# A change to a kernel

A Trainium2 kernel in raw Bass. Each change is traced through the code before it is run; then its result is given, and at the end why.

## The inputs

From the reference program:

~~~python
D_MODEL = 1024
BATCH = 1
SEQ = 256
DEPTH = 2
HEAD_DIM = 64
H_FOX = 4
H_DIFF = 4
H_STICK = 4
DIFF_V_DIM = 2 * HEAD_DIM
W_FOX = H_FOX * HEAD_DIM
W_DIFF_QK = 2 * H_DIFF * HEAD_DIM
W_DIFF = H_DIFF * DIFF_V_DIM
W_STICK = H_STICK * HEAD_DIM
N_BRANCH = 3
ROPE_THETA = 500000.0
ROPE_DIM = HEAD_DIM // 4
D_FF = 2816
CONV_WIDTH = 3
Q_BLOCK = 128
NORM_EPS = 1e-6
SPLITS = (W_FOX, W_FOX, W_FOX, W_DIFF_QK, W_DIFF_QK, W_DIFF, W_STICK, W_STICK, W_STICK, H_FOX, N_BRANCH * D_MODEL)
N_IN = 3 * W_FOX + 2 * W_DIFF_QK + W_DIFF + 3 * W_STICK + H_FOX + N_BRANCH * D_MODEL
kernel_name = "hybrid_fox_diff_stickbreaking_convffn"
_drawn_inputs = setup_inputs
def setup_inputs(seed: int = 0) -> dict:
    key = jax.random.key(seed)
    ks = jax.random.split(key, 20)
    f32 = jnp.float32
    nrm = lambda k, shp, s: jax.random.normal(k, shp, f32) * s
    return {
        'x': nrm(ks[0], (BATCH, SEQ, D_MODEL), 1.0),
        'attn_norm_g': 1.0 + nrm(ks[1], (DEPTH, D_MODEL), 0.02),
        'w_in': nrm(ks[2], (DEPTH, D_MODEL, N_IN), D_MODEL ** -0.5),
        'forget_bias': 2.0 + nrm(ks[3], (DEPTH, H_FOX), 0.5),
        'lam_q1': nrm(ks[4], (DEPTH, HEAD_DIM), 0.1),
        'lam_k1': nrm(ks[5], (DEPTH, HEAD_DIM), 0.1),
        'lam_q2': nrm(ks[6], (DEPTH, HEAD_DIM), 0.1),
        'lam_k2': nrm(ks[7], (DEPTH, HEAD_DIM), 0.1),
        'diff_subln_g': 1.0 + nrm(ks[8], (DEPTH, DIFF_V_DIM), 0.02),
        'w_br_fox': nrm(ks[9], (DEPTH, W_FOX, D_MODEL), W_FOX ** -0.5),
        'w_br_diff': nrm(ks[10], (DEPTH, W_DIFF, D_MODEL), W_DIFF ** -0.5),
        'w_br_stick': nrm(ks[11], (DEPTH, W_STICK, D_MODEL), W_STICK ** -0.5),
        'w_out': nrm(ks[12], (DEPTH, D_MODEL, D_MODEL), D_MODEL ** -0.5),
        'ffn_norm_g': 1.0 + nrm(ks[13], (DEPTH, D_MODEL), 0.02),
        'w_up': nrm(ks[14], (DEPTH, D_MODEL, 2 * D_FF), D_MODEL ** -0.5),
        'conv_w': nrm(ks[15], (DEPTH, CONV_WIDTH, 2 * D_FF), CONV_WIDTH ** -0.5),
        'conv_b': nrm(ks[16], (DEPTH, 2 * D_FF), 0.02),
        'w_down': nrm(ks[17], (DEPTH, D_FF, D_MODEL), D_FF ** -0.5),
        'final_norm_g': 1.0 + nrm(ks[18], (D_MODEL,), 0.02),
    }
def setup_inputs(seed=0):
    import zlib
    import numpy as np
    out = dict(_drawn_inputs(seed))
    spreads = {}
    factors = {'diff_subln_g': 5.201, 'ffn_norm_g': 2.912, 'conv_b': 2.925, 'final_norm_g': 2.908}
    for name, (base, spread) in spreads.items():
        noise = np.random.default_rng([zlib.crc32(name.encode()), seed]).standard_normal(out[name].shape)
        drawn = base * np.exp(spread * noise) if base else spread * noise
        out[name] = __import__('jax').numpy.asarray(drawn.astype(out[name].dtype))
    for name, factor in factors.items():
        out[name] = (out[name] * factor).astype(out[name].dtype)
    return out
~~~

## The kernel

This version passes the check below. Parts that the changes do not touch are left out, as marked.

~~~python
import math
import concourse.bass as bass
import numpy as np
from concourse import mybir
F32 = mybir.dt.float32
F32R = mybir.dt.float32r
BF16 = mybir.dt.bfloat16
I32 = mybir.dt.int32
ALU = mybir.AluOpType
ACT = mybir.ActivationFunctionType
AX = mybir.AxisListType
P = 128
D = 1024
S = 256
DEPTH = 2
HD = 64
MT = S // P
KC = D // P
COLS = 512
PIECE = 2 * COLS
RING = 6
QKV = 3072
QKV_BLOCKS = QKV // COLS
GATE_BLOCKS = 3 * D // COLS
OUT_BLOCKS = D // COLS
D_FF = 2816
STEPS = D_FF // (2 * P)
PER_BLOCK = 4
P_GATES = PER_BLOCK * QKV_BLOCKS
P_BRANCH = P_GATES + PER_BLOCK * GATE_BLOCKS
P_OUT = P_BRANCH + PER_BLOCK * OUT_BLOCKS
P_FFN = P_OUT + PER_BLOCK * OUT_BLOCKS
PIECES = P_FFN + 6 * STEPS
H_AT = KC // 2
HALVES = QKV_BLOCKS + GATE_BLOCKS + OUT_BLOCKS
EPS = 1e-6
NEG = -1e30
READ_AT_START = 6
UNITS = 8
STICK, FOX, DIFF = 0, 256, 1536
V_STICK, V_FOX, V_DIFF = 1024, 1280, 2560
G_ATTN, G_FFN, WF, FBIAS, SUBLN, NOW = 0, 8, 16, 48, 52, 180
CONV = NOW
PARAMS = CONV + 16 * STEPS
LAMS = 4 * HD
O_STICK, O_DIFF, O_FOX = 0, 256, 768
LAM_INIT = [0.8 - 0.6 * math.exp(-0.3 * l) for l in range(DEPTH)]
QUARTERS = [(0, 0), (0, 1), (1, 0), (1, 1), (0, 2), (0, 3), (1, 2), (1, 3)]
TICKS = 8 * 3
D0, D1, SB, FX = range(4)
UNIT_TICKS = [(2, 4, 8, 10), (7, 9, 13, 15), (11, 13, 17, 20), (15, 17, 21, 23)]
SUBLN_TICK = 18
IN_TURN = 2 * 4 + 2 + 3 + 10
SOFT = {D0: 0, D1: 1, FX: 2}
TURNS = {D0: 0, D1: 1, FX: 2}
SPLIT_TICKS = [3, 5, 7, 9, 11, 13, 15, 17, 19, 21, 23, 24]
class Tally:
    def __init__(self, sem):
        self.sem, self.base, self.n = sem, 0, 0
    def link(self, eng, ins):
        ins.then_inc(self.sem, 1)
        self.n += 1
        eng.wait_ge(self.sem, self.base + self.n)
    def enter(self, i, per_turn):
        kept = (self.base, self.n)
        self.base, self.n = self.base + self.n + i * per_turn, 0
        return kept
    def leave(self, kept, turns, per_turn):
        assert self.n == per_turn, (self.n, per_turn)
        self.base, self.n = kept[0], kept[1] + turns * per_turn
def build(nc, x_in, stream, params, lam_rows, rope_in, g_final, out):
    def sb(name, shape, dt=F32):
        return nc.alloc_sbuf_tensor(name, shape, dt)
    def sem(name):
        return nc.alloc_semaphore(name)
# ... lines 76 to 81 left out
    b_hi = sb("b_hi", [P, KC, S], F32R)
    b_lo = sb("b_lo", [P, KC, S], F32R)
# ... lines 84 to 87 left out
    all_params = sb("all_params", [P, DEPTH, PARAMS])
# ... lines 89 to 92 left out
    rope = sb("rope", [P, 2, 64])
# ... lines 94 to 105 left out
    lam_in = sb("lam_in", [P, DEPTH, LAMS])
# ... lines 107 to 123 left out
    ps = [nc.alloc_psum_tensor(f"bank{b}", [P, COLS], F32) for b in range(8)]
    QK_BANK, OUT_BANK = 2, 7
    QKV_BANKS = ((0, 1), (6, 7), (4, 5))
    ATTN_BANKS, FFN_BANKS = (2, 3, 4, 5), (6, 7, 4, 5)
    O_BANKS, MIXED_BANKS = (2, 3, 4, 7), (0, 1, 4, 5)
    def score_bank(unit, c):
        return ps[3 + 2 * (unit % 2) + c]
# ... lines 131 to 133 left out
    split_done = sem("split_done")
    piece_used = sem("piece_used")
    x_loaded = [sem(f"x_loaded{j}") for j in range(2)]
    params_loaded = sem("params_loaded")
    g_loaded = sem("g_loaded")
    consts_ready = sem("consts_ready")
    lam_sums = sem("lam_sums")
# ... lines 141 to 205 left out
    def pair(hi_lo, i):
        return hi_lo[:, 2 * i:2 * i + 2, :].rearrange("p k t -> p (k t)")
    def gate_cols(m, j):
        return gates[:, m, :].rearrange("p (b n) -> p b n", b=3)[:, :, j * COLS:(j + 1) * COLS]
    def diagonals(tile):
        return tile.rearrange("p (b n) -> p b n", b=3)[:, 0:3:2, :]
    block = nc.Block()
    block.__enter__()
    @block.sync
    def _(sp):
        for j in range(2):
            sp.dma_start(x[:, :, j * COLS:(j + 1) * COLS],
                         x_in.rearrange("(m p) n -> p m n", p=P)[:, :, j * COLS:(j + 1) * COLS]) \
                .then_inc(x_loaded[j], 16)
        def load(l, n, slot, free):
            sp.wait_ge(split_done, free)
            sp.dma_start(raw[:, slot, :], stream[bass.ds(l * PIECES + n, 1)].rearrange("a p n -> (a p) n")) \
                .then_inc(raw_landed[slot], 16)
        with sp.Fori(0, DEPTH) as l:
            for k in range(RING):
                load(l, k, k, l * PIECES + RING + min(k + 1 - PIECES % RING, 0))
            with sp.Fori(1, PIECES // RING) as r:
                for k in range(RING):
                    load(l, r * RING + k, k, l * PIECES + r * RING + k + 1)
            for k in range(PIECES % RING):
                n = PIECES - PIECES % RING + k
                load(l, n, k, l * PIECES + n + 1)
        sp.wait_ge(mix_added, 4 * DEPTH)
        sp.dma_start(g_fin, g_final.partition_broadcast(P)).then_inc(g_loaded, 16)
        for m in range(MT):
            sp.wait_ge(y_ready[m], 1)
            sp.dma_start(out[m * P:(m + 1) * P, :], rows[:, m, :]).then_inc(y_stored, 16)
        sp.wait_ge(y_stored, 16 * MT)
    @block.gpsimd
    def _(pool):
        g = nc.gpsimd
        pool_step.link(pool, g.memset(ident[:], 0.0))
        def cut(tile, op, fill, row, col):
            return g.affine_select(out=tile, in_=tile, pattern=[[col, P]], compare_op=op, fill=fill,
                                   base=0, channel_multiplier=row)
# ... lines 246 to 260 left out
        def stage(u, unit, q_col):
            pool.wait_ge(unit_turned, unit + 1)
            dst = staged[:, u % 2, :].rearrange("p (a m n) -> p a m n", a=2, m=MT)
            for a in range(2):
                ins = g.tensor_copy(dst[:, a], qkv[:, :, bass.ds(q_col + a * COLS, P)])
            return ins
        def rotate(u):
            t = staged[:, u % 2, :].rearrange("p (g n) -> p g n", n=HD)
            t1, t2 = t[:, :, 0:8], t[:, :, 8:16]
            cos, sin = (rope[:, i, :].rearrange("p (g n) -> p g n", n=8) for i in range(2))
            p = [rope_tmp[:, i, :].rearrange("p (g n) -> p g n", n=8) for i in range(4)]
            g.tensor_tensor(p[0], t1, cos, ALU.mult)
            g.tensor_tensor(p[1], t2, sin, ALU.mult)
            g.tensor_tensor(p[2], t2, cos, ALU.mult)
            pool_step.link(pool, g.tensor_tensor(p[3], t1, sin, ALU.mult))
            g.tensor_tensor(t1, p[0], p[1], ALU.subtract)
            return g.tensor_tensor(t2, p[2], p[3], ALU.add)
        rope_tmp = sb("rope_tmp", [P, 4, 64])
        def keep_later(tile):
            d = diagonals(tile)
            return g.tensor_tensor(d, d, later[:].unsqueeze(1).broadcast_to([P, 2, P]), ALU.mult)
        def attention_turn(l, i):
            unit = UNITS * l + 4 * i
            pool.wait_ge(block_read, READ_AT_START + 2 * ((QKV_BLOCKS + GATE_BLOCKS) * l + QKV_BLOCKS))
            for u in (D0, D1):
                pool_step.link(pool, stage(u, unit + u, DIFF + 2 * P * i + P * u))
                rotate(u).then_inc(unit_staged, 1)
            stage(SB, unit + SB, STICK + P * i).then_inc(unit_staged, 1)
            stage(FX, unit + FX, FOX + P * i).then_inc(unit_staged, 1)
            for c in range(2):
                pool.wait_ge(stick_softplus, 4 * l + 2 * i + c + 1)
                keep_later(prob_t[:, 0, c, :]).then_inc(stick_masked, 1)
        def merge(l, j, m):
            pool.wait_ge(branch_read, 12 * l + 6 * j + 3 * m + 3)
            stick, diff, fox = gated[m]
            pool_step.link(pool, g.tensor_tensor(stick, stick, diff, ALU.add))
            g.tensor_tensor(rows[:, m, j * COLS:(j + 1) * COLS], stick, fox, ALU.add).then_inc(mixed_ready, 1)
        def step_taps(l, s, par):
            pool.wait_ge(conv_done, 2 * (l * STEPS + s) + 2)
            g.tensor_copy(taps[:, par, :], all_params[:, bass.ds(l, 1), bass.ds(s * 16 + CONV, 16)]
                          .rearrange("p a n -> p (a n)")).then_inc(taps_ready, 1)
        pool.wait_ge(params_loaded, 16 * 3)
        with pool.Fori(0, DEPTH) as l:
            per_layer = 2 * 4 + MT * OUT_BLOCKS
            kept = pool_step.enter(l, per_layer)
            g.tensor_copy(now[:], all_params[:, bass.ds(l, 1), 0:NOW].rearrange("p a n -> p (a n)")) \
                .then_inc(now_ready, 1)
            with pool.Fori(0, 2) as i:
                kept_turn = pool_step.enter(i, 4)
                attention_turn(l, i)
                pool_step.leave(kept_turn, 2, 4)
            for j in range(OUT_BLOCKS):
                for m in range(MT):
                    merge(l, j, m)
            pool.wait_ge(norm_lo, 4 * (2 * l + 2))
            step_taps(l, 0, 0)
            with pool.Fori(0, 4) as i:
                for k in range(2):
# ... lines 319 to 321 left out
            pool_step.leave(kept, DEPTH, per_layer)
        pool.wait_ge(g_loaded, 16)
        for j in range(2):
            cols = slice(j * COLS, (j + 1) * COLS)
            pool.wait_ge(x_ready, 4 * DEPTH + 2 * j + 2)
            for m in range(MT):
                ins = g.tensor_tensor(rows[:, m, cols], x[:, m, cols], g_fin[:, cols], ALU.mult)
        ins.then_inc(xg_ready, 1)
    @block.scalar
    def _(act):
        a = nc.scalar
        def round_piece(l, n, slot, r, free=None):
            act.wait_ge(raw_landed[slot], 16 * (l * landed_uses[slot] + r + 1))
            act.wait_ge(piece_used, l * PIECES + n + 1 if free is None else free)
            a.activation(w_hi[:, slot, :], raw[:, slot, :], ACT.Copy).then_inc(hi_ready, 1)
        def first_piece(l, k):
            before = PIECES - PIECES % RING + k - (0 if k < PIECES % RING else RING)
            round_piece(l, k, k, 0, free=RING + l * PIECES - (PIECES - before - 1))
        def ahead(l, used, i=0, per=0):
            n = used + RING
            if n < PIECES:
                round_piece(l, n + i * per, n % RING, n // RING + i * (per // RING))
        def norm_stats(j, ready, value):
            act.wait_ge(ready, value)
            for m in range(MT):
                last = a.activation(unused[j][:, m * COLS:(m + 1) * COLS], x[:, m, j * COLS:(j + 1) * COLS], ACT.Square,
                                    accum_out=norm[:, 0, MT * j + m:MT * j + m + 1])
            last.then_inc(squares_ready, 1)
        def norm_round(n, i, banks, dst, gain):
            act.wait_ge(x_turned, 4 * n + i + 1)
            for k in range(2):
                kc = 2 * i + k
                ins = a.activation(dst[:, kc, :], ps[banks[i]][:, k * S:(k + 1) * S], ACT.Copy,
                                   scale=now[:, gain + kc:gain + kc + 1])
            ins.then_inc(norm_hi, 1)
        def read_block(l, b, m, bank, piece, dst, factor):
            if m == 0:
                act.wait_ge(half_ready, HALVES * l + b + 1)
            else:
                act.wait_ge(piece_used, RING + PIECES * l + piece + PER_BLOCK)
            a.activation(dst, ps[bank][:], ACT.Copy, scale=r_tok[:, factor + m:factor + m + 1]).then_inc(block_read, 1)
        def read_turned(unit, u):
            act.wait_ge(unit_turned, 2 + unit + 1)
            a.activation(turned[:, u % 2, :], ps[QK_BANK][:], ACT.Copy).then_inc(turned_ready, 1)
        def softmax_exp(l, i, u, c):
            k = 6 * l + 3 * i + SOFT[u]
            act.wait_ge(max_ready, 2 * k + c + 1)
            sc = score_bank(u, c)
            for q, (lo, hi) in enumerate(((0, P), (P, 3 * P))):
                col = 2 * c + q
                ins = a.activation(prob[:, u % 2, c, lo:hi], sc[:, lo:hi], ACT.Exp,
                                   bias=stats[:, u % 2, 0, col:col + 1],
                                   accum_out=stats[:, u % 2, 1, col:col + 1])
            ins.then_inc(exps_done, 1)
        def read_prob(k, u, c):
            act.wait_ge(prob_turned, k + 1)
            a.activation(prob_t[:, u % 2, c, :], score_bank(u, c)[:, 0:384], ACT.Copy).then_inc(prob_t_ready, 1)
        def read_out(unit, col):
            act.wait_ge(unit_done, unit + 1)
            a.activation(o_all[:, :, bass.ds(col, P)], ps[OUT_BANK][:, 0:2 * P].rearrange("p (m n) -> p m n", m=MT),
                         ACT.Copy).then_inc(out_read, 1)
        def stick_log(l, i, c):
            act.wait_ge(scores_ready, 2 * (UNITS * l + 4 * i + SB) + c + 1)
            t = prob[:, 0, c, :]
            act_step.link(act, a.activation(t, score_bank(0, c)[:, 0:384], ACT.Abs))
            act_step.link(act, a.activation(t, t, ACT.Exp, scale=-1.0))
            a.activation(t, t, ACT.Ln, bias=1.0).then_inc(stick_logs, 1)
        def stick_exp(l, i, c):
            act.wait_ge(stick_sums, 4 * l + 2 * i + c + 1)
            a.activation(prob[:, 0, c, :], score_bank(0, c)[:, 0:384], ACT.Exp).then_inc(stick_exps, 1)
        def round_pair(ready, value, bank, dst, i, done):
            act.wait_ge(ready, value)
            a.activation(pair(dst, i), ps[bank][:], ACT.Copy).then_inc(done, 1)
        def conv_begin(l, s, par, p):
            act.wait_ge(up_read, 4 + 2 * (STEPS * l + s) + p + 1)
            if p == 0:
                act.wait_ge(taps_ready, STEPS * l + s + 1)
            for g in range(2):
                c = 4 * (2 * p + g)
                ins = a.activation(conv[:, par, p, g, :], hidden[:, p, g, :], ACT.Identity,
                                   scale=taps[:, par, c + 2:c + 3], bias=taps[:, par, c + 3:c + 4])
            ins.then_inc(conv_begun, 1)
        def gate_tanh(l, s, par, p):
            act.wait_ge(conv_done, 4 + 2 * (STEPS * l + s) + p + 1)
            a.activation(squash[:, par, p, :], conv[:, par, p, 0, :], ACT.Tanh, scale=0.5).then_inc(tanh_done, 1)
        def round_h(l, s, par, p):
            act.wait_ge(h_ready, 2 * (STEPS * l + s) + p + 1)
            a.activation(a_hi[:, H_AT + 2 * par + p, :], conv[:, par, p, 0, :], ACT.Copy).then_inc(h_hi, 1)
        def finish_step(l, s, par, j):
            if j == 0:
                gate_tanh(l, s, par, 1)
            if j == 1:
                round_h(l, s, par, 0)
            if j == 2:
                round_h(l, s, par, 1)
        def mlp_step(l, s, par, used):
            first, i, per, count = used
            for j in range(6):
                if j < count:
                    ahead(l, first + j, i, per)
                if count == 6:
                    finish_step(l, s - 1, 1 - par, j)
                if j == 3:
                    conv_begin(l, s, par, 0)
                if j == 4:
                    conv_begin(l, s, par, 1)
                if j == 5:
                    gate_tanh(l, s, par, 0)
        act.dma_start(all_params[:], params).then_inc(params_loaded, 16)
        act.dma_start(rope[:], rope_in).then_inc(params_loaded, 16)
        act.dma_start(lam_in[:], lam_rows.partition_broadcast(P)).then_inc(params_loaded, 16)
        act.sem_inc(block_read, READ_AT_START)
        with act.Fori(0, DEPTH) as l:
            per_layer = 2 + 2 * 4
# ... lines 436 to 446 left out
            first_piece(l, 3)
            norm_stats(1, x_ready, 4 * l + 4)
            first_piece(l, 4)
            first_piece(l, 5)
            a.preload_act_table_set("natural_log_exp_and_others")
            act.wait_ge(r_ready, n1 + 1)
            with act.Fori(0, 2) as i:
                for b in range(3):
                    B = 3 * i + b
                    for j in range(PER_BLOCK):
                        ahead(l, PER_BLOCK * b + j, i, 3 * PER_BLOCK)
                        if j >= 2:
                            m = j - 2
                            read_block(l, B, m, QKV_BANKS[b][m], PER_BLOCK * B, qkv[:, m, bass.ds(B * COLS, COLS)],
# ... lines 461 to 469 left out
            with act.Fori(0, 2) as i:
                kept_turn = act_step.enter(i, 4)
                unit = UNITS * l + 4 * i
                for tick in range(TICKS + 1):
# ... lines 474 to 492 left out
                    if tick % 8 in (6, 0) and tick:
                        b, m = (tick - 1) // 8, int(tick % 8 == 0)
                        B = QKV_BLOCKS + 3 * i + b
                        read_block(l, B, m, m, PER_BLOCK * B, gates[:, m, bass.ds((3 * i + b) * COLS, COLS)], 0)
                    for j in range(3 * PER_BLOCK):
                        if SPLIT_TICKS[j] == tick:
                            ahead(l, P_GATES + j, i, 3 * PER_BLOCK)
                act_step.leave(kept_turn, 2, 4)
            for i in range(4):
                round_pair(o_turned, 4 * l + i + 1, O_BANKS[i], b_hi, i, o_hi)
            a.preload_act_table_set("exp_and_others")
            for j in range(OUT_BLOCKS):
                for m in range(MT):
                    g = gate_cols(m, j)
# ... lines 507 to 527 left out
            ahead(l, P_OUT + 7)
            act.wait_ge(r_spread, l + 1)
            a.activation(r_row[:], ps[6][:, 0:S], ACT.Copy).then_inc(r_row_ready, 1)
            mlp_step(l, 0, 0, (P_FFN, 0, 0, 4))
            with act.Fori(0, 4) as i:
                for k in range(2):
                    mlp_step(l, 2 * i + k + 1, (k + 1) % 2, (P_FFN + 4 + 6 * k, i, 12, 6))
            for s in (STEPS - 2, STEPS - 1):
                mlp_step(l, s, s % 2, (P_FFN + 4 + 6 * (s - 1), 0, 0, 6))
            for j in range(3):
                finish_step(l, STEPS - 1, (STEPS - 1) % 2, j)
            act_step.leave(kept, DEPTH, per_layer)
        norm_stats(0, x_ready, 4 * DEPTH + 2)
        norm_stats(1, x_ready, 4 * DEPTH + 4)
# ... lines 542 to 545 left out
    def _(dve):
        v = nc.vector
        def rest(l, n, slot):
            dve.wait_ge(hi_ready, l * PIECES + n + 1)
            v.tensor_tensor(w_lo[:, slot, :], raw[:, slot, :], w_hi[:, slot, :].bitcast(F32), ALU.subtract) \
                .then_inc(split_done, 1)
        def ahead(l, used, i=0, per=0):
            n = used + RING
            if n < PIECES:
                rest(l, n + i * per, n % RING)
        def inverse_root(cols):
            mean, y, t = norm[:, 1, 0:cols], norm[:, 2, 0:cols], norm[:, 3, 0:cols]
            dve_step.link(dve, v.tensor_scalar(y.bitcast(I32), mean.bitcast(I32), -0.5, float(0x5F3759DF),
                                               ALU.mult, ALU.add))
            for _ in range(3):
                dve_step.link(dve, v.tensor_tensor(t, y, mean, ALU.mult))
                dve_step.link(dve, v.scalar_tensor_tensor(out=t, in0=t, scalar=-0.5, in1=y, op0=ALU.mult, op1=ALU.mult))
                last = v.scalar_tensor_tensor(out=y, in0=t, scalar=1.5, in1=y, op0=ALU.add, op1=ALU.mult)
                if _ < 2:
                    dve_step.link(dve, last)
            return last
        def norm_factor(n):
            dve.wait_ge(squares_ready, 2 * n + 2)
            mean = norm[:, 1, 0:MT]
            dve_step.link(dve, v.tensor_tensor(mean, norm[:, 0, 0:MT], norm[:, 0, MT:2 * MT], ALU.add))
            dve_step.link(dve, v.tensor_scalar(mean, mean, 1.0 / D, EPS, ALU.mult, ALU.add))
            return inverse_root(MT)
        def keep_factor(n):
            dve_step.link(dve, norm_factor(n))
            v.tensor_copy(r_tok[:, 0:MT], norm[:, 2, 0:MT])
            v.tensor_scalar(r_tok[:, MT:2 * MT], norm[:, 2, 0:MT], HD ** -0.5, None, ALU.mult).then_inc(r_ready, 1)
        def norm_rest(n, i, banks, hi, lo, gain):
            dve.wait_ge(norm_hi, 4 * n + i + 1)
            for k in range(2):
                kc = 2 * i + k
                ins = v.scalar_tensor_tensor(out=lo[:, kc, :], in0=ps[banks[i]][:, k * S:(k + 1) * S],
                                             scalar=now[:, gain + kc:gain + kc + 1],
                                             in1=hi[:, kc, :].bitcast(F32), op0=ALU.mult, op1=ALU.subtract)
            ins.then_inc(norm_lo, 1)
        def rest_pair(ready, value, bank, hi, lo, i, done):
            dve.wait_ge(ready, value)
            v.tensor_tensor(pair(lo, i), ps[bank][:], pair(hi, i).bitcast(F32), ALU.subtract).then_inc(done, 1)
        def decays(l, i):
            dve.wait_ge(logf_ready, l + 1)
            for c in range(2):
                head = 2 * i + c
                v.tensor_scalar(decay[:, c, 0:2 * P], tri_ones[:], logf[:, 2, bass.ds(head, 1)], None, ALU.mult)
                ins = v.tensor_scalar(decay[:, c, 2 * P:3 * P], tri_ones[:, 0:P], logf[:, 2, bass.ds(head + 4, 1)],
                                      None, ALU.mult)
            ins.then_inc(decay_ready, 1)
        def softmax_max(l, i, u, c):
            dve.wait_ge(scores_ready, 2 * (UNITS * l + 4 * i + u) + c + 1)
            sc = score_bank(u, c)
            for q, (lo, hi) in enumerate(((0, P), (P, 3 * P))):
                col = 2 * c + q
                ins = v.tensor_reduce(stats[:, u % 2, 0, col:col + 1], sc[:, lo:hi], AX.X, ALU.max, negate=True)
            ins.then_inc(max_ready, 1)
# ... lines 603 to 621 left out
        def subln_square(l, i):
            dve.wait_ge(out_read, UNITS * l + 4 * i + D1 + 1)
            both = o_all[:, :, bass.ds(O_DIFF + 2 * P * i, 2 * P)]
            dve_step.link(dve, v.tensor_tensor(square, both, both, ALU.mult))
            dve_step.link(dve, v.tensor_reduce(norm[:, 0, :].rearrange("p (m h) -> p m h", m=MT),
                                               square.rearrange("p m (h n) -> p m h n", h=2), AX.X, ALU.add))
        def subln_scale(l, i):
            dve_step.link(dve, v.tensor_scalar(norm[:, 1, :], norm[:, 0, :], 1.0 / (2 * HD), EPS, ALU.mult, ALU.add))
            dve_step.link(dve, inverse_root(4))
            for m in range(MT):
                for h in range(2):
                    o = o_all[:, m, bass.ds(O_DIFF + 2 * P * i + P * h, P)]
                    ins = v.scalar_tensor_tensor(out=o, in0=o, scalar=norm[:, 2, 2 * m + h:2 * m + h + 1],
                                                 in1=now[:, SUBLN:SUBLN + P], op0=ALU.mult, op1=ALU.mult)
            ins.then_inc(diff_ready, 1)
        def softplus(l, i, c):
            dve.wait_ge(stick_logs, 4 * l + 2 * i + c + 1)
            v.scalar_tensor_tensor(out=prob_t[:, 0, c, :], in0=score_bank(0, c)[:, 0:384], scalar=0.0,
                                   in1=prob[:, 0, c, :], op0=ALU.max, op1=ALU.add).then_inc(stick_softplus, 1)
        def scale_hidden(l, s, par, p, piece):
            dve.wait_ge(piece_used, RING + PIECES * l + piece + 2 * p + 2)
            dve.wait_ge(r_row_ready, l + 1)
            v.tensor_tensor(hidden[:, p], ps[2 * par + p][:].rearrange("p (g t) -> p g t", g=2),
                            r_row[:].unsqueeze(1).broadcast_to([P, 2, S]), ALU.mult).then_inc(up_read, 1)
        def conv_finish(l, s, par, p):
            dve.wait_ge(conv_begun, 2 * (STEPS * l + s) + p + 1)
            for tap in (1, 0):
                back = 2 - tap
                for g in range(2):
                    c = 4 * (2 * p + g)
                    y = conv[:, par, p, g, back:S]
                    ins = v.scalar_tensor_tensor(out=y, in0=hidden[:, p, g, 0:S - back],
                                                 scalar=taps[:, par, c + tap:c + tap + 1], in1=y,
                                                 op0=ALU.mult, op1=ALU.add)
                if tap:
                    dve_step.link(dve, ins)
            ins.then_inc(conv_done, 1)
        def gate_value(l, s, par, p):
            dve.wait_ge(tanh_done, 2 * (STEPS * l + s) + p + 1)
            t, gate, value = squash[:, par, p, :], conv[:, par, p, 0, :], conv[:, par, p, 1, :]
            dve_step.link(dve, v.scalar_tensor_tensor(out=t, in0=t, scalar=1.0, in1=gate, op0=ALU.add, op1=ALU.mult))
            v.tensor_tensor(gate, t, value, ALU.mult).then_inc(h_ready, 1)
        def rest_h(l, s, par, p):
            dve.wait_ge(h_hi, 2 * (STEPS * l + s) + p + 1)
            v.tensor_tensor(a_lo[:, H_AT + 2 * par + p, :], conv[:, par, p, 0, :], a_hi[:, H_AT + 2 * par + p, :].bitcast(F32),
                            ALU.subtract).then_inc(h_lo, 1)
        def finish_step(l, s, par, j):
            if j == 0:
                gate_value(l, s, par, 0)
            if j == 1:
                gate_value(l, s, par, 1)
            if j == 2:
                rest_h(l, s, par, 0)
            if j == 3:
                rest_h(l, s, par, 1)
        def mlp_step(l, s, par, used):
            first, i, per, count = used
            for j in range(6):
                if j < count:
                    ahead(l, first + j, i, per)
                if count == 6:
                    finish_step(l, s - 1, 1 - par, j)
                if j in (2, 3):
                    scale_hidden(l, s, par, j - 2, first + i * per)
                if j in (4, 5):
                    conv_finish(l, s, par, j - 4)
        def add_out(ready, value, bank, m, j, done):
            dve.wait_ge(ready, value)
            part = x[:, m, j * COLS:(j + 1) * COLS]
            v.scalar_tensor_tensor(out=part, in0=ps[bank][:], scalar=0.5, in1=part,
                                   op0=ALU.mult, op1=ALU.add).then_inc(done, 1)
# ... lines 693 to 695 left out
        for j in range(2):
            dve.wait_ge(x_loaded[j], 16)
            dve.sem_inc(x_ready, 2)
        with dve.Fori(0, DEPTH) as l:
# ... lines 700 to 710 left out
            rest(l, 3, 3)
            keep_factor(n1)
            rest(l, 4, 4)
            rest(l, 5, 5)
            dve_step.link(dve, v.tensor_copy(wf_hi[:], now[:, WF:WF + 4 * KC]))
            v.tensor_tensor(wf_lo[:], now[:, WF:WF + 4 * KC], wf_hi[:].bitcast(F32), ALU.subtract) \
                .then_inc(wf_ready, 1)
            q_k = lam_in[:, bass.ds(l, 1), :].rearrange("p a (b c d) -> p (a b) c d", b=2, c=2)
            products = square[:, 0, 0:2 * HD].rearrange("p (b d) -> p b d", b=2)
            dve_step.link(dve, v.tensor_tensor(products, q_k[:, :, 0, :], q_k[:, :, 1, :], ALU.mult))
            v.tensor_reduce(lam[:, 0:2], products, AX.X, ALU.add).then_inc(lam_sums, 1)
            with dve.Fori(0, 2) as i:
                for b in range(3):
                    for j in range(PER_BLOCK):
                        ahead(l, PER_BLOCK * b + j, i, 3 * PER_BLOCK)
            dve.wait_ge(lam_exps, l + 1)
            dve_step.link(dve, v.tensor_tensor(lam[:, 4:5], lam[:, 3:4], lam[:, 2:3], ALU.subtract))
            first = lam_first[:, bass.ds(l, 1), :].rearrange("p a n -> p (a n)")
# ... lines 729 to 740 left out
            with dve.Fori(0, 2) as i:
                kept_turn = dve_step.enter(i, IN_TURN)
                for tick in range(TICKS + 1):
# ... lines 744 to 758 left out
                        subln_scale(l, i)
                    for j in range(3 * PER_BLOCK):
                        if SPLIT_TICKS[j] == tick:
                            ahead(l, P_GATES + j, i, 3 * PER_BLOCK)
                dve_step.leave(kept_turn, 2, IN_TURN)
            for i in range(4):
                rest_pair(o_hi, 4 * l + i + 1, O_BANKS[i], b_hi, b_lo, i, o_lo)
            for j in range(OUT_BLOCKS):
                for m in range(MT):
                    dve.wait_ge(gates_ready, 4 * l + 2 * j + m + 1)
                    if j == 1:
                        dve.wait_ge(mixed_ready, 4 * l + m + 1)
                    for b in range(3):
                        if m == 0:
                            dve.wait_ge(branch_ready, 6 * l + 3 * j + b + 1)
                        else:
                            dve.wait_ge(piece_used, RING + PIECES * l + P_BRANCH + PER_BLOCK * j + (1, 3, 4)[b])
                        v.scalar_tensor_tensor(out=gated[m][b], in0=gate_cols(m, j)[:, 2 - b, :], scalar=1.0,
                                               in1=ps[2 + 3 * m + b][:], op0=ALU.add, op1=ALU.mult) \
# ... lines 778 to 797 left out
            ahead(l, P_OUT + 5)
            add_out(half_ready, out_half + 2, 2, 0, 1, mix_added)
            norm_rest(n2, 0, FFN_BANKS, b_hi, b_lo, G_FFN)
            add_out(piece_used, out_used + 8, 3, 1, 1, mix_added)
            norm_rest(n2, 1, FFN_BANKS, b_hi, b_lo, G_FFN)
            norm_rest(n2, 2, FFN_BANKS, b_hi, b_lo, G_FFN)
            norm_rest(n2, 3, FFN_BANKS, b_hi, b_lo, G_FFN)
            ahead(l, P_OUT + 6)
            keep_factor(n2)
            ahead(l, P_OUT + 7)
            mlp_step(l, 0, 0, (P_FFN, 0, 0, 4))
            with dve.Fori(0, 4) as i:
                kept_turn = dve_step.enter(i, 8)
                for k in range(2):
                    mlp_step(l, 2 * i + k + 1, (k + 1) % 2, (P_FFN + 4 + 6 * k, i, 12, 6))
                dve_step.leave(kept_turn, 4, 8)
            for s in (STEPS - 2, STEPS - 1):
                mlp_step(l, s, s % 2, (P_FFN + 4 + 6 * (s - 1), 0, 0, 6))
            for j in range(4):
                finish_step(l, STEPS - 1, (STEPS - 1) % 2, j)
            for k, (j, m) in enumerate(((0, 0), (0, 1), (1, 0), (1, 1))):
                if k < 3:
                    add_out(down_ready, 3 * l + k + 1, 4 + 2 * m + j, m, j, x_ready)
# ... lines 821 to 828 left out
    def _(pe):
        t = nc.tensor
        def product(out_ap, left, right, start, stop):
            (lh, ll), (rh, rl) = left, right
            t.matmul(out_ap, lh, rh, start=start, stop=False, skip_group_check=True)
            t.matmul(out_ap, lh, rl, start=False, stop=False, skip_group_check=True)
            return t.matmul(out_ap, ll, rh, start=False, stop=stop, skip_group_check=True)
        def left_of(act_pair, kc, m):
            return [z[:, kc, m * P:(m + 1) * P] for z in act_pair]
        def right_of(slot, k):
            return [z[:, slot, k * COLS:(k + 1) * COLS] for z in (w_hi, w_lo)]
        def quarter(l, n, slot, act_pair, bank, m, i):
            if m == 0:
                pe.wait_ge(split_done, RING + PIECES * l + n + 1)
            for k in range(2):
                ins = product(bank[:], left_of(act_pair, 2 * i + k, m), right_of(slot, k),
                              start=(i == 0 and k == 0), stop=(i == 3 and k == 1))
            if m == 1:
                ins.then_inc(piece_used, 1)
            elif i == 3:
                ins.then_inc(half_ready, 1)
        def turn_rows(src, i, bank, done):
            for k in range(2):
                for m in range(MT):
                    ins = t.transpose(ps[bank][:, k * S + m * P:k * S + (m + 1) * P],
                                      src[:, m, (2 * i + k) * P:(2 * i + k + 1) * P], ident[:])
            ins.then_inc(done, 1)
        def turn_x(ready, value, pairs, banks):
            pe.wait_ge(ready, value)
            for i in pairs:
                turn_rows(x, i, banks[i], x_turned)
        def turn_unit(unit, u):
            pe.wait_ge(unit_staged, unit + 1)
            for b in range(4):
                ins = t.transpose(ps[QK_BANK][:, b * P:(b + 1) * P], staged[:, u % 2, b * P:(b + 1) * P], ident[:])
            ins.then_inc(unit_turned, 1)
        def heads_of(u, c):
            both = turned[c * HD:(c + 1) * HD, u % 2, :]
            return both[:, 0:S], both[:, S:2 * S]
        def add(out_ap, left, right, start=False, stop=False):
            return t.matmul(out_ap, left, right, start=start, stop=stop, skip_group_check=True)
# ... lines 870 to 885 left out
        def turn_prob(l, i, u):
            k = 8 * l + 4 * i + TURNS[u]
            for c in range(2 if u == FX else 1):
                pe.wait_ge(prob_ready, k + c + 1)
                for b in range(3):
                    ins = t.transpose(score_bank(u, c)[:, b * P:(b + 1) * P], prob[:, u % 2, c, b * P:(b + 1) * P],
                                      ident[:])
                ins.then_inc(prob_turned, 1)
        def stick_scores(l, i):
            pe.wait_ge(turned_ready, UNITS * l + 4 * i + SB + 1)
            for c in range(2):
                q, k = heads_of(SB, c)
                sc = score_bank(SB, c)
                add(sc[:, 0:S], k[:, 0:P], q, start=True)
                add(sc[:, S:3 * P], k[:, P:S], q[:, P:S]).then_inc(scores_ready, 1)
        def stick_sum(l, i):
            for c in range(2):
                pe.wait_ge(stick_masked, 4 * l + 2 * i + c + 1)
                sc, sp = score_bank(SB, c), prob_t[:, 0, c, :]
                add(sc[:, 0:S], neg_from[:, 0:P], sp[:, 0:S])
                add(sc[:, P:S], neg_from[:, P:2 * P], sp[:, S:3 * P])
                add(sc[:, S:3 * P], neg_from[:, 0:P], sp[:, S:3 * P])
                add(sc[:, 0:P], ident_bf[:], later_bf[:])
                add(sc[:, S:3 * P], ident_bf[:], later_bf[:], stop=True).then_inc(stick_sums, 1)
# ... lines 910 to 925 left out
        def branch(l, j, m, i):
# ... lines 927 to 932 left out
            if m == 0:
                pe.wait_ge(split_done, RING + PIECES * l + n + 1)
            for k in range(2):
                ins = product(ps[2 + 3 * m + b][:], left_of((b_hi, b_lo), 2 * i + k, m),
# ... lines 937 to 941 left out
        def chunk(l, s, par, j, kcs, slot):
            p, g = j // 2, j % 2
            for kc in kcs:
                ins = product(ps[2 * par + p][:, g * S:(g + 1) * S],
                              [z[:, slot, kc * P:(kc + 1) * P] for z in (w_hi, w_lo)],
                              [z[:, kc, :] for z in (b_hi, b_lo)],
                              start=(kc == 0 and g == 0), stop=(kc == KC - 1 and g == 1))
            return ins
        def up(l, s, par, slots, piece):
            for j in range(4):
                if j % 2 == 0:
                    pe.wait_ge(up_read, 2 * (STEPS * l + s) + j // 2 + 1)
                pe.wait_ge(split_done, RING + PIECES * l + piece + j + 1)
                chunk(l, s, par, j, range(KC), slots[j]).then_inc(piece_used, 1)
        def spread_factor(l):
            pe.wait_ge(r_ready, 2 * l + 2)
            for m in range(MT):
                ins = add(ps[6][:, m * P:(m + 1) * P], r_tok[:, m:m + 1].broadcast_to([P, P]), ident[:],
                          start=True, stop=True)
            ins.then_inc(r_spread, 1)
        def first_up(l, n2, slots):
            for j in range(4):
                pe.wait_ge(split_done, RING + PIECES * l + P_FFN + j + 1)
                for i in range(2):
                    if j == 0:
# ... lines 967 to 978 left out
        def down(l, s, par, slots, piece, final=False):
# ... lines 980 to 993 left out
        def slots_from(n, count):
            return [(n + k) % RING for k in range(count)]
# ... lines 996 to 1000 left out
        with pe.Fori(0, DEPTH) as l:
            n1, n2 = 2 * l, 2 * l + 1
            with pe.Fori(0, 2) as turn:
                for b in range(3):
                    B = 3 * turn + b
# ... lines 1006 to 1024 left out
            with pe.Fori(0, 2) as turn:
                for tick in range(TICKS):
# ... lines 1027 to 1037 left out
                    B = 3 * turn + b
# ... lines 1039 to 1088 left out
def _blocks(w):
    n = w.shape[1] // COLS
    return w.reshape(PER_BLOCK, 2, P, n, COLS).transpose(3, 0, 2, 1, 4).reshape(n * PER_BLOCK, P, PIECE)
# ... lines 1092 to 1107 left out
def _params(l, g_attn, w_in, g_ffn, bias, subln, conv_w, conv_b):
    def tall(v):
        return v.reshape(-1, P).T
    def wide(v):
        return np.broadcast_to(v.reshape(1, -1), (P, v.size))
    wf = w_in[:, QKV:QKV + 4].reshape(KC, P, 4).transpose(1, 0, 2).reshape(P, 4 * KC)
    conv = np.concatenate([conv_w, conv_b[None]], axis=0)
    conv = conv.reshape(4, 2, STEPS, 2, P).transpose(4, 2, 3, 1, 0).reshape(P, 16 * STEPS)
    return np.concatenate([tall(g_attn), tall(g_ffn), wf, wide(bias), wide(subln), conv], axis=1)
def kernel(x, attn_norm_g, w_in, forget_bias, lam_q1, lam_k1, lam_q2, lam_k2, diff_subln_g, w_br_fox,
# ... lines 1118 to 1121 left out
    stream, params = [], []
# ... lines 1123 to 1127 left out
    lam_rows = np.stack([a["lam_q1"], a["lam_k1"], a["lam_q2"], a["lam_k2"]], axis=1)
# ... lines 1129 to 1142 left out
    args = [nc.dram_tensor(n, v.shape, F32, kind="ExternalInput").ap() for n, v in arrays.items()]
    args.append(nc.dram_tensor("y", (S, D), F32, kind="ExternalOutput").ap())
# ... lines 1145 to 1148 left out
~~~

## The check

Each version is built for the chip and then run in the instruction-level simulator with its race detector on. The run must end, and the outputs must be finite and agree with the reference within bounds. A version can fail by a data race, a semaphore race, a deadlock, NaN or inf, wrong values, a read of memory that it has not written, or a refusal by the build. The simulator fills memory that was never written with NaN and refuses most reads of bytes that still belong to an earlier tile.

## Change 1, to the kernel above

~~~diff
--- before.py
+++ after.py
@@ -49,11 +49,11 @@
 TICKS = 8 * 3
 D0, D1, SB, FX = range(4)
 UNIT_TICKS = [(2, 4, 8, 10), (7, 9, 13, 15), (11, 13, 17, 20), (15, 17, 21, 23)]
-SUBLN_TICK = 18
+SUBLN_TICK = 20
 IN_TURN = 2 * 4 + 2 + 3 + 10
 SOFT = {D0: 0, D1: 1, FX: 2}
 TURNS = {D0: 0, D1: 1, FX: 2}
-SPLIT_TICKS = [3, 5, 7, 9, 11, 13, 15, 17, 19, 21, 23, 24]
+SPLIT_TICKS = [1, 3, 5, 7, 9, 11, 13, 15, 17, 19, 21, 23]
 class Tally:
     def __init__(self, sem):
         self.sem, self.base, self.n = sem, 0, 0
@@ -134,7 +134,10 @@
     split_done = sem("split_done")
     piece_used = sem("piece_used")
     x_loaded = [sem(f"x_loaded{j}") for j in range(2)]
-    params_loaded = sem("params_loaded")
+    gains_loaded = sem("gains_loaded")
+    rope_loaded = sem("rope_loaded")
+    conv_loaded = sem("conv_loaded")
+    lam_loaded = sem("lam_loaded")
     g_loaded = sem("g_loaded")
     consts_ready = sem("consts_ready")
     lam_sums = sem("lam_sums")
@@ -209,14 +212,14 @@
         return gates[:, m, :].rearrange("p (b n) -> p b n", b=3)[:, :, j * COLS:(j + 1) * COLS]
     def diagonals(tile):
         return tile.rearrange("p (b n) -> p b n", b=3)[:, 0:3:2, :]
+    def load_x(eng, j):
+        cols = slice(j * COLS, (j + 1) * COLS)
+        eng.dma_start(x[:, :, cols], x_in.rearrange("(m p) n -> p m n", p=P)[:, :, cols]).then_inc(x_loaded[j], 16)
     block = nc.Block()
     block.__enter__()
     @block.sync
     def _(sp):
-        for j in range(2):
-            sp.dma_start(x[:, :, j * COLS:(j + 1) * COLS],
-                         x_in.rearrange("(m p) n -> p m n", p=P)[:, :, j * COLS:(j + 1) * COLS]) \
-                .then_inc(x_loaded[j], 16)
+        load_x(sp, 0)
         def load(l, n, slot, free):
             sp.wait_ge(split_done, free)
             sp.dma_start(raw[:, slot, :], stream[bass.ds(l * PIECES + n, 1)].rearrange("a p n -> (a p) n")) \
@@ -299,12 +302,13 @@
             pool.wait_ge(conv_done, 2 * (l * STEPS + s) + 2)
             g.tensor_copy(taps[:, par, :], all_params[:, bass.ds(l, 1), bass.ds(s * 16 + CONV, 16)]
                           .rearrange("p a n -> p (a n)")).then_inc(taps_ready, 1)
-        pool.wait_ge(params_loaded, 16 * 3)
+        pool.wait_ge(gains_loaded, 16)
         with pool.Fori(0, DEPTH) as l:
             per_layer = 2 * 4 + MT * OUT_BLOCKS
             kept = pool_step.enter(l, per_layer)
             g.tensor_copy(now[:], all_params[:, bass.ds(l, 1), 0:NOW].rearrange("p a n -> p (a n)")) \
                 .then_inc(now_ready, 1)
+            pool.wait_ge(rope_loaded, 16)
             with pool.Fori(0, 2) as i:
                 kept_turn = pool_step.enter(i, 4)
                 attention_turn(l, i)
@@ -312,6 +316,7 @@
             for j in range(OUT_BLOCKS):
                 for m in range(MT):
                     merge(l, j, m)
+            pool.wait_ge(conv_loaded, 16)
             pool.wait_ge(norm_lo, 4 * (2 * l + 2))
             step_taps(l, 0, 0)
             with pool.Fori(0, 4) as i:
@@ -414,22 +419,39 @@
                 round_h(l, s, par, 0)
             if j == 2:
                 round_h(l, s, par, 1)
-        def mlp_step(l, s, par, used):
-            first, i, per, count = used
+        def first_step(l):
+            for j in range(4):
+                ahead(l, P_FFN + j)
+                if j < 2:
+                    conv_begin(l, 0, 0, j)
+                if j == 2:
+                    gate_tanh(l, 0, 0, 0)
+        def mlp_step(l, s, par, first, i, per):
             for j in range(6):
-                if j < count:
-                    ahead(l, first + j, i, per)
-                if count == 6:
-                    finish_step(l, s - 1, 1 - par, j)
+                ahead(l, first + j, i, per)
+                finish_step(l, s - 1, 1 - par, j)
                 if j == 3:
                     conv_begin(l, s, par, 0)
                 if j == 4:
                     conv_begin(l, s, par, 1)
                 if j == 5:
                     gate_tanh(l, s, par, 0)
-        act.dma_start(all_params[:], params).then_inc(params_loaded, 16)
-        act.dma_start(rope[:], rope_in).then_inc(params_loaded, 16)
-        act.dma_start(lam_in[:], lam_rows.partition_broadcast(P)).then_inc(params_loaded, 16)
+        def last_step(l, s, par):
+            ahead(l, PIECES - RING - 2)
+            finish_step(l, s - 1, 1 - par, 0)
+            ahead(l, PIECES - RING - 1)
+            finish_step(l, s - 1, 1 - par, 1)
+            finish_step(l, s - 1, 1 - par, 2)
+            for p in range(2):
+                conv_begin(l, s, par, p)
+                gate_tanh(l, s, par, p)
+                round_h(l, s, par, p)
+        act.dma_start(all_params[:, :, 0:NOW], params[:, :, 0:NOW]).then_inc(gains_loaded, 16)
+        load_x(act, 1)
+        act.dma_start(lam_in[:], lam_rows.partition_broadcast(P)).then_inc(lam_loaded, 16)
+        act.dma_start(rope[:], rope_in).then_inc(rope_loaded, 16)
+        act.dma_start(all_params[:, :, NOW:PARAMS], params[:, :, NOW:PARAMS]).then_inc(conv_loaded, 16)
+        a.preload_act_table_set("natural_log_exp_and_others")
         act.sem_inc(block_read, READ_AT_START)
         with act.Fori(0, DEPTH) as l:
             per_layer = 2 + 2 * 4
@@ -447,14 +469,13 @@
             first_piece(l, 3)
             norm_stats(1, x_ready, 4 * l + 4)
             first_piece(l, 4)
-            first_piece(l, 5)
             a.preload_act_table_set("natural_log_exp_and_others")
             act.wait_ge(r_ready, n1 + 1)
             with act.Fori(0, 2) as i:
                 for b in range(3):
                     B = 3 * i + b
                     for j in range(PER_BLOCK):
-                        ahead(l, PER_BLOCK * b + j, i, 3 * PER_BLOCK)
+                        ahead(l, PER_BLOCK * b + j - 1, i, 3 * PER_BLOCK)
                         if j >= 2:
                             m = j - 2
                             read_block(l, B, m, QKV_BANKS[b][m], PER_BLOCK * B, qkv[:, m, bass.ds(B * COLS, COLS)],
@@ -496,10 +517,11 @@
                         read_block(l, B, m, m, PER_BLOCK * B, gates[:, m, bass.ds((3 * i + b) * COLS, COLS)], 0)
                     for j in range(3 * PER_BLOCK):
                         if SPLIT_TICKS[j] == tick:
-                            ahead(l, P_GATES + j, i, 3 * PER_BLOCK)
+                            ahead(l, P_GATES + j - 1, i, 3 * PER_BLOCK)
                 act_step.leave(kept_turn, 2, 4)
             for i in range(4):
                 round_pair(o_turned, 4 * l + i + 1, O_BANKS[i], b_hi, i, o_hi)
+            ahead(l, P_BRANCH - 1)
             a.preload_act_table_set("exp_and_others")
             for j in range(OUT_BLOCKS):
                 for m in range(MT):
@@ -528,14 +550,12 @@
             ahead(l, P_OUT + 7)
             act.wait_ge(r_spread, l + 1)
             a.activation(r_row[:], ps[6][:, 0:S], ACT.Copy).then_inc(r_row_ready, 1)
-            mlp_step(l, 0, 0, (P_FFN, 0, 0, 4))
+            first_step(l)
             with act.Fori(0, 4) as i:
                 for k in range(2):
-                    mlp_step(l, 2 * i + k + 1, (k + 1) % 2, (P_FFN + 4 + 6 * k, i, 12, 6))
-            for s in (STEPS - 2, STEPS - 1):
-                mlp_step(l, s, s % 2, (P_FFN + 4 + 6 * (s - 1), 0, 0, 6))
-            for j in range(3):
-                finish_step(l, STEPS - 1, (STEPS - 1) % 2, j)
+                    mlp_step(l, 2 * i + k + 1, (k + 1) % 2, P_FFN + 4 + 6 * k, i, 12)
+            mlp_step(l, STEPS - 2, STEPS % 2, PIECES - 14, 0, 0)
+            last_step(l, STEPS - 1, (STEPS - 1) % 2)
             act_step.leave(kept, DEPTH, per_layer)
         norm_stats(0, x_ready, 4 * DEPTH + 2)
         norm_stats(1, x_ready, 4 * DEPTH + 4)
@@ -670,21 +690,42 @@
                 gate_value(l, s, par, 0)
             if j == 1:
                 gate_value(l, s, par, 1)
-            if j == 2:
-                rest_h(l, s, par, 0)
             if j == 3:
                 rest_h(l, s, par, 1)
-        def mlp_step(l, s, par, used):
-            first, i, per, count = used
+        def first_step(l):
+            scale_hidden(l, 0, 0, 0, P_FFN)
+            ahead(l, P_FFN)
+            scale_hidden(l, 0, 0, 1, P_FFN)
+            conv_finish(l, 0, 0, 0)
+            ahead(l, P_FFN + 1)
+            conv_finish(l, 0, 0, 1)
+            ahead(l, P_FFN + 2)
+            ahead(l, P_FFN + 3)
+        def mlp_step(l, s, par, first, i, per):
             for j in range(6):
-                if j < count:
-                    ahead(l, first + j, i, per)
-                if count == 6:
-                    finish_step(l, s - 1, 1 - par, j)
+                if j == 2:
+                    rest_h(l, s - 1, 1 - par, 0)
+                ahead(l, first + j, i, per)
+                finish_step(l, s - 1, 1 - par, j)
                 if j in (2, 3):
                     scale_hidden(l, s, par, j - 2, first + i * per)
                 if j in (4, 5):
                     conv_finish(l, s, par, j - 4)
+        def last_step(l, s, par, first):
+            ahead(l, PIECES - RING - 2)
+            gate_value(l, s - 1, 1 - par, 0)
+            ahead(l, PIECES - RING - 1)
+            gate_value(l, s - 1, 1 - par, 1)
+            rest_h(l, s - 1, 1 - par, 0)
+            scale_hidden(l, s, par, 0, first)
+            rest_h(l, s - 1, 1 - par, 1)
+            conv_finish(l, s, par, 0)
+            gate_value(l, s, par, 0)
+            scale_hidden(l, s, par, 1, first)
+            rest_h(l, s, par, 0)
+            conv_finish(l, s, par, 1)
+            gate_value(l, s, par, 1)
+            rest_h(l, s, par, 1)
         def add_out(ready, value, bank, m, j, done):
             dve.wait_ge(ready, value)
             part = x[:, m, j * COLS:(j + 1) * COLS]
@@ -711,18 +752,18 @@
             rest(l, 3, 3)
             keep_factor(n1)
             rest(l, 4, 4)
-            rest(l, 5, 5)
             dve_step.link(dve, v.tensor_copy(wf_hi[:], now[:, WF:WF + 4 * KC]))
             v.tensor_tensor(wf_lo[:], now[:, WF:WF + 4 * KC], wf_hi[:].bitcast(F32), ALU.subtract) \
                 .then_inc(wf_ready, 1)
             q_k = lam_in[:, bass.ds(l, 1), :].rearrange("p a (b c d) -> p (a b) c d", b=2, c=2)
             products = square[:, 0, 0:2 * HD].rearrange("p (b d) -> p b d", b=2)
+            dve.wait_ge(lam_loaded, 16)
             dve_step.link(dve, v.tensor_tensor(products, q_k[:, :, 0, :], q_k[:, :, 1, :], ALU.mult))
             v.tensor_reduce(lam[:, 0:2], products, AX.X, ALU.add).then_inc(lam_sums, 1)
             with dve.Fori(0, 2) as i:
                 for b in range(3):
                     for j in range(PER_BLOCK):
-                        ahead(l, PER_BLOCK * b + j, i, 3 * PER_BLOCK)
+                        ahead(l, PER_BLOCK * b + j - 1, i, 3 * PER_BLOCK)
             dve.wait_ge(lam_exps, l + 1)
             dve_step.link(dve, v.tensor_tensor(lam[:, 4:5], lam[:, 3:4], lam[:, 2:3], ALU.subtract))
             first = lam_first[:, bass.ds(l, 1), :].rearrange("p a n -> p (a n)")
@@ -759,10 +800,11 @@
                         subln_scale(l, i)
                     for j in range(3 * PER_BLOCK):
                         if SPLIT_TICKS[j] == tick:
-                            ahead(l, P_GATES + j, i, 3 * PER_BLOCK)
+                            ahead(l, P_GATES + j - 1, i, 3 * PER_BLOCK)
                 dve_step.leave(kept_turn, 2, IN_TURN)
             for i in range(4):
                 rest_pair(o_hi, 4 * l + i + 1, O_BANKS[i], b_hi, b_lo, i, o_lo)
+            ahead(l, P_BRANCH - 1)
             for j in range(OUT_BLOCKS):
                 for m in range(MT):
                     dve.wait_ge(gates_ready, 4 * l + 2 * j + m + 1)
@@ -798,23 +840,21 @@
             ahead(l, P_OUT + 5)
             add_out(half_ready, out_half + 2, 2, 0, 1, mix_added)
             norm_rest(n2, 0, FFN_BANKS, b_hi, b_lo, G_FFN)
+            norm_rest(n2, 1, FFN_BANKS, b_hi, b_lo, G_FFN)
             add_out(piece_used, out_used + 8, 3, 1, 1, mix_added)
-            norm_rest(n2, 1, FFN_BANKS, b_hi, b_lo, G_FFN)
             norm_rest(n2, 2, FFN_BANKS, b_hi, b_lo, G_FFN)
             norm_rest(n2, 3, FFN_BANKS, b_hi, b_lo, G_FFN)
             ahead(l, P_OUT + 6)
             keep_factor(n2)
             ahead(l, P_OUT + 7)
-            mlp_step(l, 0, 0, (P_FFN, 0, 0, 4))
+            first_step(l)
             with dve.Fori(0, 4) as i:
                 kept_turn = dve_step.enter(i, 8)
                 for k in range(2):
-                    mlp_step(l, 2 * i + k + 1, (k + 1) % 2, (P_FFN + 4 + 6 * k, i, 12, 6))
+                    mlp_step(l, 2 * i + k + 1, (k + 1) % 2, P_FFN + 4 + 6 * k, i, 12)
                 dve_step.leave(kept_turn, 4, 8)
-            for s in (STEPS - 2, STEPS - 1):
-                mlp_step(l, s, s % 2, (P_FFN + 4 + 6 * (s - 1), 0, 0, 6))
-            for j in range(4):
-                finish_step(l, STEPS - 1, (STEPS - 1) % 2, j)
+            mlp_step(l, STEPS - 2, STEPS % 2, PIECES - 14, 0, 0)
+            last_step(l, STEPS - 1, (STEPS - 1) % 2, PIECES - 8)
             for k, (j, m) in enumerate(((0, 0), (0, 1), (1, 0), (1, 1))):
                 if k < 3:
                     add_out(down_ready, 3 * l + k + 1, 4 + 2 * m + j, m, j, x_ready)
~~~

### Trace

1. The hunks in order.
- `SUBLN_TICK` goes 18 to 20; `SPLIT_TICKS` becomes 1, 3, ..., 23.
- `params_loaded` becomes `gains_loaded`, `rope_loaded`, `conv_loaded`, `lam_loaded`.
- `load_x`: half 0 of `x` on sync, half 1 on the scalar queue.
- Pool waits on the gains, rope and conv semaphores at three places.
- Scalar: `first_step`, a leaner `mlp_step`, `last_step`, five DMAs and an extra table preload.
- `first_piece(l, 5)` and `rest(l, 5, 5)` go; every `ahead` in the QKV and gate loops is one piece earlier, with `ahead(l, P_BRANCH - 1)` added after the gates.
- Vector: the same split of the MLP, `rest_h` for p = 0 ahead of `ahead`, a `lam_loaded` wait, and `norm_rest(n2, 1)` before the bank 3 `add_out`.

2. Constants: `P_GATES`=24, `P_BRANCH`=48, `P_OUT`=56, `P_FFN`=64, `PIECES`=130, 130 % 6 = 4.

3. Parameter loads. Is some byte read before it lands? Pool copies `all_params[..., 0:NOW]` after `gains_loaded` 16; the DMA writes exactly 0:180. `step_taps` reads columns from 180 up, after `pool.wait_ge(conv_loaded, 16)`; that DMA writes 180:356, and 180 + 16·11 = 356, so the two cover the row. `rotate` reads `rope` after `rope_loaded`. The printed reader of `lam_in` is the vector product, directly after `dve.wait_ge(lam_loaded, 16)`. Each semaphore takes one DMA of 16, so no increments of two DMAs mix; the Trainium skill's DMA page warns of exactly that sharing, and says the full 16 means all data landed.

4. `x` half 1 on the other queue. Queue order is not needed: vector waits `x_loaded[j]` for each j before adding 2 to `x_ready`, and `norm_stats(1, x_ready, 4 * l + 4)` needs both additions. Ordered.

5. Piece 5. The first trip calls `ahead(l, -1, 0, 12)`: n = 5, slot 5, r = 0. Its wait is `piece_used >= 130l + 6`. With the RING offset seen in `RING + PIECES * l + ...`, that is met at once for l = 0 and after all of layer 0's pieces for l = 1. The removed call waited for 130l + 2, so this is stronger. Can it hang? Layer 0's last pieces depend on nothing in layer 1, so no. Sync's load of slot 5 waits `split_done` 130l + 6, also reached. For i = 1 the call gives n = 17, slot 17 % 6 = 5, r = 2: consistent.

6. Sequence of pieces. QKV gives n = 5..16 and 17..28; gates with `P_GATES + j - 1` give 29..40 and 41..52; `ahead(l, P_BRANCH - 1)` gives 53. The old gates ended at 53 too, so the branch part (left out) starts at the same n. Vector makes the same calls, so its `hi_ready` value 130l + n + 1 matches scalar's order, `split_done` stays in piece order and no slot is skipped.

7. Gate ticks. PE releases pieces at q = 2, 3, 6, 7 of each eight ticks. Entry j waits for piece j - 1: j = 1 at tick 3 for the piece released at tick 2; j = 4 at tick 9 for tick 7; j = 11 at tick 23 for tick 22. Tick 1 waits for the previous turn's last piece. In the other direction, turn-relative piece 5 is rounded at tick 1 and first needed at tick 9; piece 11 at tick 13, needed at tick 21. No wait points forward.

8. `SUBLN_TICK`. The lines that test it are left out. `subln_square` waits for D1's `out_read`, and D1's last tick is 15, so a later place can only wait less. The outputs are normalised in place, and `diff_ready` serves the turn of `o_all` after the loop. `IN_TURN` counts 2 + 11 links for these two functions, unaltered if both still fall inside ticks 0..24; for 20 that is plausible but not printed.

9. `norm_rest(n2, 1)` before `add_out(..., 3, 1, 1, ...)`. Is there a cycle? Pair 1 turns columns 256..511, half j = 0 of `x`, whose two additions come earlier. It needs scalar's `norm_round(n2, 1)` not to stand behind a wait for the fourth `mix_added`. Those scalar and PE lines are left out; pair 0 already ran before this `add_out`, and `turn_x` takes pairs together. Bank 7 against bank 3: no bank conflict. An unseen risk remains.

10. `first_step`. Pieces 64..69 are split by `ahead(l, P_OUT + 7)`, so PE can run the four chunks of step 0.
- Vector `scale_hidden` p = 0 waits for pieces 64 and 65 and for `r_row`, which scalar makes before `first_step`.
- Scalar rounds 70, then `conv_begin` 0 on that `up_read`; vector's `ahead` 70 needs only the rounding.
- Vector scales p = 1 before `conv_finish` 0, so scalar's `conv_begin` 1 is fed; `gate_tanh` 0 follows `conv_finish` 0.
No cycle. `hidden[:, 0]` and `hidden[:, 1]` are distinct.

11. Middle step, s = 5: first = 92, up pieces 92..95, then presumably two down pieces (PE `down` is left out). `rest_h(4, 0)` before `ahead(94)` waits `h_hi`, made by scalar at j = 1 after `gate_value` 0 of vector's j = 0. Does it overwrite `a_lo` while PE still reads it for step 2? Vector's `ahead` at j = 0 waited for a rounding that itself waited for piece 92, later in PE order than step 2's down. Closed by `piece_used` through `hi_ready`.

12. Last steps. s = 9 has first = 116 = `PIECES - 14`, par 11 % 2 = 1, and rounds 122..127. `last_step` rounds 128 and 129 and passes first = 122 = `PIECES - 8`. Pairing scalar with vector:
- tanh(9,1) precedes `ahead(123)`, so `gate_value(9,1)` runs.
- Roundings (9,0) and (9,1) meet the two `rest_h`.
- `scale_hidden(10,0)` feeds `conv_begin`, then `conv_finish`, tanh, `gate_value`, `round_h`.
- Vector issues `scale_hidden(10,1)` before waiting on `h_hi` of (10,0), and scalar reaches `conv_begin(10,1)` after that rounding.
Every wait's producer stands earlier. Semaphore orders stay p = 0, p = 1.

13. Reuse in the last step. `conv_begin(10,0)` overwrites `conv` par 0, last read by `rest_h(8, ...)` in step 9; it waits for step 10's `up_read`, issued later on vector. `round_h(10,0)` replaces an `a_hi` chunk used by step 8's down; that `up_read` needed `piece_used` through piece 123. Both close.

14. Link counts. The loop still has 8 per turn. Tail: `first_step` 2, s = 9 has 4, `last_step` 6; formerly 2 + 4 + 4 + 2. Both total 12, so the assertions in `leave` hold. Scalar's MLP links nothing.

15. Operands: DMA slices into SBUF, and the same engine instructions on the same tiles; nothing touches PSUM from Pool or DMA. The extra preload only changes a table, and `preload_act_table_set("exp_and_others")` still precedes tanh.

16. Weighing: no fault is found. The riskiest new access is the early rounding into slot 5, closed by `act.wait_ge(piece_used, l * PIECES + n + 1 ...)`. The chief doubt is the unseen scalar order around `norm_round(n2, 1)`, which could only show as a deadlock. The forecast is a pass.

Verdict before the run: it passes the check (chance of passing: 84 in 100).

### Result

The version passed the check.

## Why change 1 passed

A near version deadlocked:

~~~text
DeadlockException: Deadlock detected!
simulate(): machine quiescent with 32 timeline(s) still parked — deadlock:
  core 0 I-3149: parked on SemWait { wait: SyncWait { sync_type: semaphore, id: 175, ant_name: Some("down_ready"), wait_mode: sem_ge_reg, wait_value: None, wait_reg: Some("DVE_tmp_3146") }, receive_overhead_ns: 7 }
  core 0 I-5193: parked on SemWait { wait: SyncWait { sync_type: semaphore, id: 107, ant_name: Some("split_done"), wait_mode: sem_ge_reg, wait_value: None, wait_reg: Some("PE_tmp_5190") }, receive_overhead_ns: 29 }
[cut]
~~~

From that version to this one:

~~~diff
--- before.py
+++ after.py
@@ -438,6 +438,9 @@
                     gate_tanh(l, s, par, 0)
         def last_step(l, s, par):
-            for j in range(3):
-                finish_step(l, s - 1, 1 - par, j)
+            ahead(l, PIECES - RING - 2)
+            finish_step(l, s - 1, 1 - par, 0)
+            ahead(l, PIECES - RING - 1)
+            finish_step(l, s - 1, 1 - par, 1)
+            finish_step(l, s - 1, 1 - par, 2)
             for p in range(2):
                 conv_begin(l, s, par, p)
@@ -710,5 +713,7 @@
                     conv_finish(l, s, par, j - 4)
         def last_step(l, s, par, first):
+            ahead(l, PIECES - RING - 2)
             gate_value(l, s - 1, 1 - par, 0)
+            ahead(l, PIECES - RING - 1)
             gate_value(l, s - 1, 1 - par, 1)
             rest_h(l, s - 1, 1 - par, 0)
~~~

The change replaces the generic tail of the MLP with `last_step`, and the easiest thing to lose is the final pair of pieces. `mlp_step(l, STEPS - 2, STEPS % 2, PIECES - 14, 0, 0)` covers used pieces 116 to 121, so n = 122 to 127. Pieces 128 and 129 come only from `ahead(l, PIECES - RING - 2)` and `ahead(l, PIECES - RING - 1)`, used 122 and 123. They must stand in both streams: scalar makes `w_hi` and `hi_ready`, vector makes `w_lo` and `split_done`. The version has all four calls, each before the waits that depend on it, so every layer splits 130 pieces.

The near version lacks all four. Its splitting stops at piece 127. PE is parked on `split_done` and vector on `down_ready`, as printed. The register values are not printed, so the piece is inferred: likely 128 in the first layer, the first of the last step's two down pieces (130 = 64 + 6·11). Without that product `down_ready` is never raised and `add_out(down_ready, ...)` waits for ever.

The deciding rule comes from the code: a `wait_ge` ends only if the producers' increments reach its value.

The trace in hindsight. The forecast was right. Step 12 decided it: it counted 122..127 in step 9's call and 128 and 129 in `last_step`, then paired scalar with vector without a backward wait. Step 16 looked elsewhere: it called slot 5 the riskiest new access and the scalar order around `norm_round(n2, 1)` the chief doubt. Both hold, and the near run points to the tail. No step's conclusion is false, but the word "early" in step 16 is wrong: the rounding of piece 5 now stands after `act.wait_ge(r_ready, n1 + 1)` and, as step 5 says, waits for more than before, so it comes later. Recounted and sound are the offsets in steps 5 to 7, piece 69 in step 10, the reuse in steps 11 and 13, and the 12 tail links in step 14. Steps 7, 8 and 9 rested partly on left-out lines, as did `down` in step 11. The pass settles, in the simulator, step 9's doubt about the order around `norm_rest(n2, 1)` and step 8's about the tick; it settles nothing for the chip.

To carry over. When a generic loop tail is unrolled in a kernel with a prefetch ring, count the prefetched pieces to the last one on every engine that produces them, and check that the consumer's final semaphore value is still reached.
